# A change to a kernel

A Trainium2 kernel in Tile. Each change is traced through the code before it is run; then its result is given, and at the end why.

## The inputs

From the reference program:

~~~python
D_MODEL = 2048
BATCH = 1
SEQ = 256
DEPTH = 2
N_MIXERS = 2
N_A_LAYERS = (DEPTH + 1) // 2
N_B_LAYERS = DEPTH // 2
BRANCH_WIDTH = D_MODEL
SGU_CHUNK = 128
SGU_GROUPS = 16
SGU_GROUP_WIDTH = BRANCH_WIDTH // SGU_GROUPS
MOBA_HEADS = 16
MOBA_HEAD_DIM = BRANCH_WIDTH // MOBA_HEADS
MOBA_BLOCK = 256
MOBA_TOP_K = 3
MOBA_Q_CHUNK = 16
PLE_DIM = 256
LN_EPS = 1e-5
DEEPNORM_ALPHA = (2 * DEPTH) ** 0.25
DEEPNORM_BETA = (8 * DEPTH) ** -0.25
kernel_name = "hybrid_sgu_moba_deepnorm_ple"
_drawn_inputs = setup_inputs
def setup_inputs(seed: int = 0) -> dict:
    key = jax.random.key(seed)
    ks = jax.random.split(key, 14)
    D, W = D_MODEL, BRANCH_WIDTH
    f32 = jnp.float32
    x = jax.random.normal(ks[0], (BATCH, SEQ, D), f32)
    p = jax.random.normal(ks[1], (DEPTH, BATCH, SEQ, PLE_DIM), f32)
    w_in_a = jax.random.normal(ks[2], (N_A_LAYERS, D, 3 * W), f32) * D ** -0.5
    sgu_norm_g = 1.0 + 0.05 * jax.random.normal(ks[3], (N_A_LAYERS, W), f32)
    sgu_norm_b = 0.05 * jax.random.normal(ks[4], (N_A_LAYERS, W), f32)
    w_s = jax.random.normal(ks[5], (N_A_LAYERS, SGU_GROUPS, SGU_CHUNK, SGU_CHUNK), f32) * SGU_CHUNK ** -0.5
    b_s = 1.0 + 0.1 * jax.random.normal(ks[6], (N_A_LAYERS, SGU_GROUPS, SGU_CHUNK), f32)
    w_in_b = jax.random.normal(ks[7], (N_B_LAYERS, D, 4 * W), f32) * D ** -0.5
    w_out = jax.random.normal(ks[8], (DEPTH, W, D), f32) * (W ** -0.5 * DEEPNORM_BETA)
    ln_g = 1.0 + 0.05 * jax.random.normal(ks[9], (DEPTH, D), f32)
    ln_b = 0.05 * jax.random.normal(ks[10], (DEPTH, D), f32)
    w_ple_gate = jax.random.normal(ks[11], (DEPTH, D, D), f32) * D ** -0.5
    w_ple_proj = jax.random.normal(ks[12], (DEPTH, PLE_DIM, D), f32) * PLE_DIM ** -0.5
    return {"x": x, "p": p, "w_in_a": w_in_a, "sgu_norm_g": sgu_norm_g,
            "sgu_norm_b": sgu_norm_b, "w_s": w_s, "b_s": b_s, "w_in_b": w_in_b,
            "w_out": w_out, "ln_g": ln_g, "ln_b": ln_b,
            "w_ple_gate": w_ple_gate, "w_ple_proj": w_ple_proj}
def setup_inputs(seed=0):
    import zlib
    import numpy as np
    out = dict(_drawn_inputs(seed))
    spreads = {}
    factors = {'sgu_norm_g': 23.188, 'sgu_norm_b': 22.864, 'b_s': 5.06}
    for name, (base, spread) in spreads.items():
        noise = np.random.default_rng([zlib.crc32(name.encode()), seed]).standard_normal(out[name].shape)
        drawn = base * np.exp(spread * noise) if base else spread * noise
        out[name] = __import__('jax').numpy.asarray(drawn.astype(out[name].dtype))
    for name, factor in factors.items():
        out[name] = (out[name] * factor).astype(out[name].dtype)
    return out
~~~

## The kernel

This version passes the check below. Lines that stand in the diff are not repeated here, as marked.

~~~python
from contextlib import ExitStack
import concourse.bass as bass
import concourse.tile as tile
from concourse import mybir
from concourse._compat import with_exitstack
from concourse.masks import make_identity
F32 = mybir.dt.float32
F32R = mybir.dt.float32r
AF = mybir.ActivationFunctionType
ALU = mybir.AluOpType
P = 128
D = 2048
S = 256
KT = D // P
NM = S // P
NS = D // 512
PLE = 256
DEPTH = 2
EPS = 1e-5
ALPHA = (2 * DEPTH) ** 0.25
HD = 128
QK_SCALE = HD ** -0.5
MASKED = -3.0e38
AHEAD = 2
# ... lines 25 to 32 stand in the diff
def decoder_trunk(ctx: ExitStack, tc: tile.TileContext, xT, pT, wv_a, wu_a, wz_a, w_sT, b_s,
                  wv_b, wqkz_b, w_out, w_gate, w_proj, cols, out):
    nc = tc.nc
    consts = ctx.enter_context(tc.tile_pool(name="consts", bufs=1))
# ... lines 37 to 47 stand in the diff
        return t.rearrange("p (i s) -> p i s", i=2)
    def split(src, n="s", g=2):
        t = t4(n).rearrange("p (g h s) -> p g h s", g=g, h=2)
        src = src.rearrange("p (g s) -> p g s", g=g)
# ... lines 52 to 106 stand in the diff
    def tick():
        due = [t for t in later if t[0] <= 1]
# ... lines 109 to 152 stand in the diff
                    three(i, m, [n])
        else:
            for i in range(len(ks)):
# ... lines 156 to 161 stand in the diff
    xs = [None] * KT
    def load_x(k):
# ... lines 164 to 170 stand in the diff
            c = raw[:, i * S:(i + 1) * S]
            nc.sync.dma_start(c, xT[:, i, :])
            nc.scalar.activation(t[:, i, 0, :], c, AF.Copy)
            nc.vector.tensor_sub(t[:, i, 1, :], c, f32(t[:, i, 0, :]))
# ... lines 175 to 181 stand in the diff
        nc.sync.dma_start(raw, w_sT[:, c])
# ... lines 183 to 203 stand in the diff
        if k < 2:
            order = [(m, n) for n in range(NS) for m in range(NM)]
        elif k == KT - 1:
            order = [(m, n) for m in range(NM) for n in range(NS)]
# ... lines 208 to 417 stand in the diff
        banks = [[bank("y") for _ in range(2)] for _ in range(NM)]
        for c in range(KT // 2):
# ... lines 420 to 440 stand in the diff
        mx = small.tile([P, NM], F32, name="mx")
        sm = small.tile([P, NM], F32, name="sum")
        for m in range(NM):
            nc.vector.tensor_reduce(mx[:, m:m + 1], s[:, blocks[m]], axis=mybir.AxisListType.X, op=ALU.max)
        nc.vector.tensor_scalar(mx, mx, -QK_SCALE, None, op0=ALU.mult)
        for m in range(NM):
            nc.scalar.activation(s[:, blocks[m]], s[:, blocks[m]], AF.Exp, scale=QK_SCALE,
                                 bias=mx[:, m:m + 1], accum_out=sm[:, m:m + 1])
# ... lines 449 to 455 stand in the diff
            nc.tensor.transpose(tp[:, b * P:(b + 1) * P], s[:, b * P:(b + 1) * P], ident)
        p = t4("pb").rearrange("p (h s) -> p h s", h=2)
        nc.scalar.activation(p[:, 0, w3], tp[:, w3], AF.Copy)
# ... lines 459 to 486 stand in the diff
    import concourse.bacc as bacc
    from concourse.bass_utils import run_bass_kernel_spmd
    def lay(a):
        return np.ascontiguousarray(np.asarray(a))
    def by_column(w):
        w = np.asarray(w)
        return lay(w.reshape(w.shape[0] // P, P, w.shape[1] // P, P).transpose(2, 1, 0, 3)).reshape(
            w.shape[1] // P, P, -1)
    def by_half(w):
        w = np.asarray(w)
        return lay(w.reshape(w.shape[0] // (2 * P), 2, P, 2, D // 2).transpose(3, 0, 2, 1, 4)).reshape(
            2, w.shape[0] // (2 * P), P, D)
    x, p, w_in_a, w_in_b = (np.asarray(a) for a in (x, p, w_in_a, w_in_b))
    wa, wb = w_in_a[0], w_in_b[0]
    def tiles_of(a):
        a = np.asarray(a)
        return a.reshape(-1, KT, P).transpose(2, 0, 1)
    ln_g, ln_b = np.asarray(ln_g), np.asarray(ln_b)
    vecs = np.stack([np.asarray(sgu_norm_g)[0], np.asarray(sgu_norm_b)[0], ln_g[0], ln_b[0], ln_g[1], ln_b[1]])
    arrays = {
        "xT": lay(x[0].T.reshape(KT, P, S).transpose(1, 0, 2)),
        "pT": lay(p[:, 0].transpose(0, 2, 1).reshape(DEPTH, PLE // P, P, S).transpose(0, 2, 1, 3)),
        "wv_a": lay(wa[:, D:2 * D].reshape(KT, P, D)),
        "wu_a": by_column(wa[:, :D]),
        "wz_a": by_column(wa[:, 2 * D:]),
        "w_sT": lay(np.asarray(w_s)[0].transpose(2, 0, 1).reshape(P, KT * P)),
        "b_s": lay(np.asarray(b_s)[0].reshape(-1)),
        "wv_b": by_half(wb[:, 2 * D:3 * D]),
        "wqkz_b": by_column(np.concatenate([wb[:, :2 * D], wb[:, 3 * D:]], axis=1)),
        "w_out": np.stack([by_column(w) for w in np.asarray(w_out)]),
        "w_gate": np.stack([by_column(w) for w in np.asarray(w_ple_gate)]),
        "w_proj": np.stack([by_half(w)[:, 0] for w in np.asarray(w_ple_proj)]),
        "cols": lay(tiles_of(vecs)),
    }
    nc = bacc.Bacc("TRN2", target_bir_lowering=False, num_devices=1)
    args = [nc.dram_tensor(f"in_{k}", a.shape, mybir.dt.from_np(a.dtype), kind="ExternalInput").ap()
            for k, a in arrays.items()]
    o = nc.dram_tensor("out", (D, S), F32, kind="ExternalOutput").ap()
    with tile.TileContext(nc) as tc:
        decoder_trunk(tc, *args, o)
    r = run_bass_kernel_spmd(nc, [{f"in_{k}": a for k, a in arrays.items()}], core_ids=[0])
    return lay(r.results[0]["out"].T).reshape(1, S, D)
~~~

## The check

Each version is built for the chip and then run in the instruction-level simulator with its race detector on. The run must end, and the outputs must be finite and agree with the reference within bounds. A version can fail by a data race, a semaphore race, a deadlock, NaN or inf, wrong values, a read of memory that it has not written, or a refusal by the build. The simulator fills memory that was never written with NaN and refuses most reads of bytes that still belong to an earlier tile. Tile gives a tile its slot at its first write; tiles of one tag take their slots in the order in which the code first writes them, while other ready work may be reordered; a deadlock over slots is found when the kernel is built.

## Change 1, to the kernel above

~~~diff
--- before.py
+++ after.py
@@ -25,8 +25,9 @@
 PARTS = 2
 POOL_LO = (0, 1)
 WARM = 7
-NT4 = 21
-NT2 = 18
+NT4 = 20
+NR4 = 12
+NT2 = 5
 def f32(ap):
     return ap.bitcast(F32)
 @with_exitstack
@@ -37,11 +38,14 @@
     wpool = ctx.enter_context(tc.tile_pool(name="wpool", bufs=3))
     act = ctx.enter_context(tc.tile_pool(name="act", bufs=1))
     small = ctx.enter_context(tc.tile_pool(name="small", bufs=4))
+    dram = ctx.enter_context(tc.tile_pool(name="dram", bufs=1, space=bass.MemoryType.DRAM))
     psum = ctx.enter_context(tc.tile_pool(name="psum", bufs=8, space=bass.MemoryType.PSUM))
     def t2(name):
         return act.tile([P, 512], F32, name=name, tag="t2", bufs=NT2)
     def t4(name):
         return act.tile([P, 1024], F32R, name=name, tag="t4", bufs=NT4)
+    def r4(name):
+        return act.tile([P, NM, 512], F32, name=name, tag="r4", bufs=NR4)
     def bank(name):
         return psum.tile([P, 512], F32, name=name, tag="bank", bufs=8)
     def in2(t):
@@ -52,55 +56,67 @@
         nc.scalar.activation(t[:, :, 0, :], src, AF.Copy)
         nc.vector.tensor_sub(t[:, :, 1, :], src, f32(t[:, :, 0, :]))
         return t
-    def of_two(t):
-        return [t[:, i] for i in range(2)]
-    on_pool = set()
-    chunks = [wv_a[k] for k in range(KT)] + [wu_a[f] for f in range(KT)] + [wz_a[f] for f in range(KT)]
+    def by_blocks(w):
+        return [("p (b k c) -> p k b c", dict(b=4, k=4),
+                 w[4 * n:4 * n + 4, :, 512 * c:512 * c + 512].rearrange("b p e -> p b e"))
+                for n in range(NS) for c in range(4)]
+    def flat(src):
+        return [("", {}, src.rearrange("p (b e) -> p b e", b=4))]
+    chunks = []
+    for k in range(KT):
+        chunks += flat(wv_a[k])
+    chunks += by_blocks(wu_a) + by_blocks(wz_a)
     for i in range(DEPTH):
         if i == 1:
-            chunks += [wv_b[h, c] for h in range(2) for c in range(KT // 2)]
-            chunks += [wqkz_b[j * KT + h] for h in range(KT) for j in range(2)]
-            chunks += [wqkz_b[2 * KT + f] for f in range(KT)]
-        chunks += [w_out[i, f] for f in range(KT)]
-        chunks += [w_proj[i, h] for h in range(2)]
-        on_pool.update(len(chunks) + f for f in POOL_LO)
-        chunks += [w_gate[i, f] for f in range(KT)]
+            for h in range(2):
+                for c in range(KT // 2):
+                    chunks += flat(wv_b[h, c])
+            q, k = by_blocks(wqkz_b[0:KT]), by_blocks(wqkz_b[KT:2 * KT])
+            for n in range(NS):
+                chunks += q[4 * n:4 * n + 4] + k[4 * n:4 * n + 4]
+            chunks += by_blocks(wqkz_b[2 * KT:3 * KT])
+        chunks += by_blocks(w_out[i])
+        chunks += flat(w_proj[i, 0]) + flat(w_proj[i, 1])
+        chunks += by_blocks(w_gate[i])
     ready = []
     taken = [0]
     def load_weights():
-        src = chunks[len(ready)]
+        pat, kw, src = chunks[len(ready)]
         hi = wpool.tile([P, D], F32R, name="wh", tag="wh")
         lo = wpool.tile([P, D], F32R, name="wl", tag="wl")
         parts = 4 if len(ready) < 3 else PARTS
         n = D // parts
         for i in range(parts):
             c = slice(i * n, (i + 1) * n)
+            b = slice(i * 4 // parts, (i + 1) * 4 // parts)
             raw = wpool.tile([P, D // PARTS], F32, name="wr", tag="wr", bufs=4)[:, 0:n]
-            nc.sync.dma_start(raw, src[:, c])
+            nc.sync.dma_start(raw.rearrange("p (b e) -> p b e", b=4 // parts), src[:, b])
             nc.scalar.activation(hi[:, c], raw, AF.Copy)
-            (nc.gpsimd if len(ready) in on_pool else nc.vector).tensor_sub(lo[:, c], raw, f32(hi[:, c]))
-        ready.append((hi, lo))
+            nc.vector.tensor_sub(lo[:, c], raw, f32(hi[:, c]))
+        ready.append((pat, kw, hi, lo))
     def weights(ahead=AHEAD):
         while len(ready) < min(taken[0] + 1 + ahead, len(chunks)):
             load_weights()
         taken[0] += 1
-        hl, ready[taken[0] - 1] = ready[taken[0] - 1], None
-        return hl
+        w, ready[taken[0] - 1] = ready[taken[0] - 1], None
+        return w
     ident = consts.tile([P, P], F32, name="ident")
     make_identity(nc, ident)
-    ones = consts.tile([P, P], F32R, name="ones")
-    nc.gpsimd.memset(f32(ones), 1.0)
-    avg = consts.tile([P, P], F32R, name="avg")
-    nc.gpsimd.memset(f32(avg), 1.0 / D)
     half = consts.tile([P, NM], F32, name="half")
     nc.gpsimd.memset(half, -0.5)
-    col = consts.tile([P, 6, KT], F32, name="col")
-    nc.gpsimd.dma_start(col, cols)
+    colp = consts.tile([P, P], F32, name="colp")
+    nc.gpsimd.memset(colp, 0.0)
+    nc.gpsimd.dma_start(colp[:, 0:6 * KT].rearrange("p (i k) -> p i k", i=6), cols)
+    bsp = consts.tile([P, P], F32, name="bsp")
+    nc.gpsimd.memset(bsp, 0.0)
+    nc.gpsimd.dma_start(bsp[0:KT, :], b_s.rearrange("(g t) -> g t", t=P))
     causal = consts.tile([P, 3, P], F32, name="causal")
     nc.gpsimd.memset(causal, 0.0)
     for b in (0, 2):
         nc.gpsimd.affine_select(out=causal[:, b, :], in_=causal[:, b, :], pattern=[[-1, P]],
                                 compare_op=ALU.is_ge, fill=MASKED, base=0, channel_multiplier=1)
+    bsT = consts.tile([P, KT], F32, name="bsT")
+    vecs = dram.tile([6 * KT, P], F32, name="vecs")
     later = []
     def at(units, f, *args):
         later.append([units, f, args])
@@ -109,44 +125,42 @@
         later[:] = [[n - 1, f, a] for n, f, a in later if n > 1]
         for _, f, a in due:
             f(*a)
-    def column_units(n, xs, step=KT, joined=False):
-        ps = [bank("f") for _ in range(n)]
-        ws_ = []
-        for k0 in range(0, KT, step):
-            for u in range(n):
-                if k0 == 0:
-                    ws_.append([t.rearrange("p (k c) -> p k c", k=KT) for t in weights()])
-                wh, wl = ws_[u]
-                for k in range(k0, k0 + step):
-                    lh = (ps[u][:, 0:S], wl[:, k, :], xs[k][:, 0, :])
-                    if joined:
-                        ms = [(ps[u][:, 0:S], wh[:, k, :], xs[k][:, h, :]) for h in range(2)] + [lh]
-                    else:
-                        ms = [(ps[u], wh[:, k, :], xs[k].rearrange("p h s -> p (h s)"))]
-                        ms.insert(k < KT - 1, lh)
-                    for j, m in enumerate(ms):
-                        nc.tensor.matmul(*m, start=k == 0 and j == 0,
-                                         stop=k == KT - 1 and j == len(ms) - 1, skip_group_check=True)
-                if k0 + step == KT:
-                    tick()
-        return ps
-    def halves_sum(o, ps):
-        nc.scalar.activation(o, ps[:, 0:S], AF.Copy)
-        nc.vector.tensor_add(o, o, ps[:, S:2 * S])
+    def turn_vectors():
+        tp = bank("tv")
+        nc.tensor.transpose(tp[:, 0:P], colp, ident)
+        nc.tensor.transpose(tp[:, P:2 * P], bsp, ident)
+        t = t2("tv")
+        nc.scalar.activation(t[:, 0:2 * P], tp[:, 0:2 * P], AF.Copy)
+        nc.vector.tensor_copy(bsT, t[:, P:P + KT])
+        nc.gpsimd.dma_start(vecs, t[0:6 * KT, 0:P])
+    def gain_bias(i, n):
+        t = r4("gb")
+        for j in range(2):
+            v = vecs[(2 * i + j) * KT + 4 * n:(2 * i + j) * KT + 4 * n + 4, :].rearrange("k c -> (k c)")
+            nc.gpsimd.dma_start(t[:, j, :], v.partition_broadcast(P))
+        return t
     def row_unit(banks, ks, xs, order=None):
         NN = len(banks[0])
-        wh, wl = (t.rearrange("p (k n c) -> p k n c", k=len(ks), n=NN) for t in weights())
+        pat, kw, wh, wl = weights()
+        if pat:
+            wh, wl = ([w.rearrange(pat, **kw)[:, i] for i in range(len(ks))] for w in (wh, wl))
+            wh, wl = [[w] for w in wh], [[w] for w in wl]
+        else:
+            wh, wl = ([[w.rearrange("p (k n c) -> p k n c", k=len(ks), n=NN)[:, i, n] for n in range(NN)]
+                       for i in range(len(ks))] for w in (wh, wl))
         def three(i, m, ns):
             k = ks[i]
             c = slice(m * P, (m + 1) * P)
             xh, xl = xs[k][:, 0, c], xs[k][:, 1, c]
             first, last = k == 0, k == KT - 1
+            def o(n):
+                return banks[m][n].rearrange("p (b c) -> p b c", b=4) if pat else banks[m][n]
             for n in ns:
-                nc.tensor.matmul(banks[m][n], xh, wh[:, i, n, :], start=first, stop=False)
+                nc.tensor.matmul(o(n), xh, wh[i][n], start=first, stop=False)
             for n in ns:
-                nc.tensor.matmul(banks[m][n], xl, wh[:, i, n, :], start=False, stop=False)
+                nc.tensor.matmul(o(n), xl, wh[i][n], start=False, stop=False)
             for n in ns:
-                nc.tensor.matmul(banks[m][n], xh, wl[:, i, n, :], start=False, stop=last)
+                nc.tensor.matmul(o(n), xh, wl[i][n], start=False, stop=last)
         if order:
             for m, n in order:
                 for i in range(len(ks)):
@@ -156,6 +170,21 @@
                 for m in range(NM):
                     three(i, m, range(NN))
         tick()
+    both = [(m, 0) for m in range(NM)]
+    def row_slice(xs, name="y"):
+        banks = [[bank(name)] for _ in range(NM)]
+        for c in range(4):
+            row_unit(banks, range(4 * c, 4 * c + 4), xs, both if c == 3 else None)
+        return [b[0] for b in banks]
+    def turn(xs, j, rows, n="t"):
+        tp = bank("tp")
+        for u in range(2):
+            f = 2 * j + u
+            for m in range(NM):
+                nc.tensor.transpose(tp[:, u * S + m * P:u * S + (m + 1) * P],
+                                    rows[f // 4][:, m, (f % 4) * P:(f % 4 + 1) * P], ident)
+        t = split(tp, n)
+        xs[2 * j:2 * j + 2] = [t[:, u] for u in range(2)]
     warm = bank("warm")
     for _ in range(WARM):
         nc.tensor.matmul(warm[:, 0:P], ident, ident, start=True, stop=True)
@@ -164,7 +193,8 @@
         raw = t2("xr")
         if k:
             nc.sync.dma_start(in2(raw), xT[:, k:k + 2, :])
-            xs[k:k + 2] = of_two(split(raw, "x"))
+            t = split(raw, "x")
+            xs[k:k + 2] = [t[:, u] for u in range(2)]
             return
         t = t4("x").rearrange("p (k h s) -> p k h s", k=2, h=2)
         for i in range(2):
@@ -175,7 +205,7 @@
             xs[i] = t[:, i]
             if i == 0:
                 load_weights()
-    ws, bs, q4 = [None] * 4, [None] * 4, [None] * 4
+    ws = [None] * 4
     def load_mixing(j):
         raw = t2("wsr")
         c = slice(j * 512, (j + 1) * 512)
@@ -183,21 +213,13 @@
         nc.gpsimd.affine_select(out=raw, in_=raw, pattern=[[0, 4], [1, P]], compare_op=ALU.is_ge,
                                 fill=0.0, base=0, channel_multiplier=-1)
         ws[j] = split(raw, "ws", 4)
-        bs[j] = t2("bs")
-        nc.sync.dma_start(bs[j], b_s[c].partition_broadcast(P))
-    def mixing_bias(j):
-        rp = bank("rs")
-        rp4 = rp.rearrange("p (g t) -> p g t", g=4)
-        nc.tensor.matmul(rp4, ones, ws[j][:, :, 0, :], start=True, stop=False)
-        nc.tensor.matmul(rp4, ones, ws[j][:, :, 1, :], start=False, stop=True)
-        q4[j] = t2("q4")
-        for i in range(4):
-            c = slice(i * P, (i + 1) * P)
-            nc.vector.scalar_tensor_tensor(q4[j][:, c], rp[:, c], col[:, 1, 4 * j + i:4 * j + i + 1],
-                                           bs[j][:, c], op0=ALU.mult, op1=ALU.add)
     load_x(0)
+    at(3, turn_vectors)
     for j in range(4):
         at(5 + 2 * j, load_mixing, j)
+    vgb = [None] * NS
+    for n in range(NS):
+        at(12 + n, lambda n: vgb.__setitem__(n, gain_bias(0, n)), n)
     vb = [[bank("v") for _ in range(NS)] for _ in range(NM)]
     for k in range(KT):
         order = None
@@ -208,210 +230,169 @@
         row_unit(vb, (k,), xs, order)
         if k % 2 == 0 and k + 2 < KT:
             load_x(k + 2)
-    v = [[None] * NS for _ in range(NM)]
-    vst = small.tile([P, NM, NS, 6], F32, name="vst")
-    vmv = small.tile([P, NM, 2], F32, name="vmv")
-    vs = [[None] * NS for _ in range(NM)]
+    v = [r4("v") for n in range(NS)]
+    vst = small.tile([P, NM, NS, 6], F32, name="vst", bufs=1)
+    vmv = small.tile([P, NM, 2], F32, name="vmv", bufs=1)
     for m in range(NM):
         for n in range(NS):
-            v[m][n] = t2("v")
-            nc.scalar.activation(v[m][n], vb[m][n], AF.Gelu_apprx_tanh)
-            nc.vector.bn_stats(vst[:, m, n, :], v[m][n])
+            nc.scalar.activation(v[n][:, m, :], vb[m][n], AF.Gelu_apprx_tanh)
+            nc.vector.bn_stats(vst[:, m, n, :], v[n][:, m, :])
         nc.vector.bn_aggr(vmv[:, m, :], vst[:, m])
-    vrs = small.tile([P, NM], F32, name="vrs")
+    vrs = small.tile([P, NM], F32, name="vrs", bufs=1)
     nc.vector.tensor_scalar(vrs, vmv[:, :, 1], EPS, None, op0=ALU.add)
     nc.gpsimd.tensor_tensor(vrs, vrs, half, op=ALU.pow)
+    def normalise(r, gb, m, mean, rstd):
+        o = r[:, m, :]
+        nc.vector.scalar_tensor_tensor(o, o, mean, gb[:, 0, :], op0=ALU.subtract, op1=ALU.mult)
+        nc.vector.scalar_tensor_tensor(o, o, rstd, gb[:, 1, :], op0=ALU.mult, op1=ALU.add)
+    vs = [None] * (KT // 2)
     def norm_v(n):
         for m in range(NM):
-            nc.vector.tensor_scalar(v[m][n], v[m][n], vmv[:, m, 0:1], vrs[:, m:m + 1],
-                                    op0=ALU.subtract, op1=ALU.mult)
-            vs[m][n] = split(v[m][n], "vn", 1)[:, 0]
-    us = [None] * (KT // 2)
-    def spatial(f):
-        s = t2("s")
+            normalise(v[n], vgb[n], m, vmv[:, m, 0:1], vrs[:, m:m + 1])
         for i in range(2):
-            g = 2 * f + i
-            sp = bank("sp").rearrange("p (m h t) -> p m h t", m=NM, h=2)
+            t = t4("vs").rearrange("p (h m c) -> p h m c", h=2, m=NM)
+            src = v[n][:, :, i * 256:(i + 1) * 256]
+            nc.scalar.activation(t[:, 0], src, AF.Copy)
+            nc.vector.tensor_sub(t[:, 1], src, f32(t[:, 0]))
+            vs[2 * n + i] = t
+    us = [None] * NS
+    def spatial(j):
+        sp = bank("sp").rearrange("p (g m c) -> p g m c", g=2, m=NM)
+        for i in range(2):
+            g = 2 * j + i
             w = ws[g // 4][:, g % 4]
-            for m in range(NM):
-                vh, vl = (vs[m][g // 4][:, j, (g % 4) * P:(g % 4 + 1) * P] for j in range(2))
-                nc.tensor.matmul(sp[:, m], vh, w, start=True, stop=False, skip_group_check=True)
-                nc.tensor.matmul(sp[:, m, 0, :], vl, w[:, 0, :], start=False, stop=True,
-                                 skip_group_check=True)
-            q = q4[g // 4][:, (g % 4) * P:(g % 4 + 1) * P]
-            o = s[:, i * S:(i + 1) * S].rearrange("p (m t) -> p m t", m=NM)
-            nc.vector.scalar_tensor_tensor(o, sp[:, :, 0, :], col[:, 0, g:g + 1],
-                                           q[:, None, :].to_broadcast([P, NM, P]), op0=ALU.mult, op1=ALU.add)
-            nc.vector.scalar_tensor_tensor(o, sp[:, :, 1, :], col[:, 0, g:g + 1], o,
-                                           op0=ALU.mult, op1=ALU.add)
-        nc.vector.tensor_mul(us[f], us[f], s)
-    def feature_pairs(emit, xs, n=KT // 2, step=KT):
-        for j in range(n):
-            t = t2("fp")
-            first = column_units(2, xs, step) if step < KT and j == 0 else []
-            for i in range(2):
-                halves_sum(t[:, i * S:(i + 1) * S], first[i] if first else column_units(1, xs)[0])
-            emit(j, t)
+            vh, vl = (vs[j][:, h, :, i * P:(i + 1) * P] for h in range(2))
+            for a, (wt, vt) in enumerate(((w[:, 0, :], vh), (w[:, 0, :], vl), (w[:, 1, :], vh))):
+                nc.tensor.matmul(sp[:, i], wt, vt, start=a == 0, stop=a == 2, skip_group_check=True)
+        for i in range(2):
+            g = 2 * j + i
+            o = us[g // 4][:, :, (g % 4) * P:(g % 4 + 1) * P]
+            nc.vector.scalar_tensor_tensor(o, sp[:, i], bsT[:, g:g + 1], o, op0=ALU.add, op1=ALU.mult)
     for n in range(NS):
         at(2 * n + 1, norm_v, n)
-        at(2 * n + 2, mixing_bias, n)
-    for f in range(KT // 2):
-        at(2 * f + 5, spatial, f)
-    def gelu_u(j, t):
-        nc.scalar.activation(t, t, AF.Gelu_apprx_tanh)
-        us[j] = t
-    feature_pairs(gelu_u, xs)
-    def gated(o):
-        br = []
-        def emit(j, t):
-            nc.scalar.activation(t, t, AF.Silu)
-            nc.vector.tensor_mul(t, t, o[j])
-            br.extend(of_two(split(t, "b")))
-        feature_pairs(emit, xs)
+    for j in range(KT // 2):
+        at(2 * j + 6, spatial, j)
+    for n in range(NS):
+        y = row_slice(xs, "u")
+        us[n] = r4("u")
+        for m in range(NM):
+            nc.scalar.activation(us[n][:, m, :], y[m], AF.Gelu_apprx_tanh)
+    def gated(o, xs):
+        br = [None] * KT
+        for n in range(NS):
+            y = row_slice(xs, "z")
+            for m in range(NM):
+                t = t2("sz")
+                nc.scalar.activation(t, y[m], AF.Silu)
+                nc.vector.tensor_mul(o[n][:, m, :], o[n][:, m, :], t)
+            for i in range(2):
+                at(1 + i, turn, br, 2 * n + i, o, "b")
         return br
-    br = gated(us)
-    def after(i, br, R):
+    R = [None] * NS
+    def rows_of_x(n):
+        R[n] = r4("r")
+        raw = [t2("xq") for _ in range(2)]
+        for i in range(2):
+            nc.sync.dma_start(in2(raw[i]), xT[:, 4 * n + 2 * i:4 * n + 2 * i + 2, :])
+        for m in range(NM):
+            tp = bank("tx")
+            for f in range(4):
+                nc.tensor.transpose(tp[:, f * P:(f + 1) * P],
+                                    raw[f // 2][:, (f % 2) * S + m * P:(f % 2) * S + (m + 1) * P], ident)
+            nc.scalar.activation(R[n][:, m, :], tp, AF.Copy)
+    for n in range(NS):
+        at(4 * n + 4, rows_of_x, n)
+    br = gated(us, xs)
+    def after(i, br):
         ps_ = t2("pr")
         nc.sync.dma_start(in2(ps_), pT[i])
-        pk = of_two(split(ps_, "p"))
-        acc = t2("acc")
-        sd, sq = acc[:, 0:S], acc[:, S:2 * S]
-        def rows(f):
-            return R[f // 2][:, (f % 2) * S:(f % 2 + 1) * S]
-        acc0 = t2("acc0")
-        c0 = acc0[:, 0:S]
-        shift = acc0[:, S:2 * S]
-        H = KT // 2
-        def square(f, q):
-            nc.scalar.activation(q, rows(f), AF.Square)
-        def gather(f):
-            if f == 0:
-                square(f, sq)
-                nc.vector.tensor_copy(sd, rows(0))
-            else:
-                q = t2("q")[:, 0:S]
-                square(f, q)
-                nc.vector.tensor_add(sd, sd, rows(f))
-                nc.vector.tensor_add(sq, sq, q)
-        first = column_units(2, br, 8)
-        for f in range(H):
-            ps = first[f] if f < 2 else column_units(1, br)[0]
-            r = rows(f)
-            nc.vector.scalar_tensor_tensor(r, r, ALPHA, ps[:, 0:S], op0=ALU.mult, op1=ALU.add)
-            nc.vector.tensor_add(r, r, ps[:, S:2 * S])
-            if f == 1:
-                nc.vector.tensor_add(c0, rows(0), rows(1))
-            elif f:
-                nc.vector.tensor_add(c0, c0, rows(f))
-        ch = t4("ch")
-        nc.scalar.activation(ch[:, 0:S], c0, AF.Copy)
-        nc.vector.tensor_sub(ch[:, S:2 * S], c0, f32(ch[:, 0:S]))
-        for f in range(H, KT):
-            last = f == KT - 1
-            ps = column_units(1, br, joined=last)[0]
-            if f == H:
-                cb = bank("cb")
-                nc.tensor.matmul(cb[:, 0:S], avg, ch[:, 0:S], start=True, stop=False)
-                nc.tensor.matmul(cb[:, 0:S], avg, ch[:, S:2 * S], start=False, stop=True)
-                nc.scalar.activation(shift, cb[:, 0:S], AF.Copy, scale=2.0)
-            r = rows(f)
-            if f == H:
-                nc.vector.scalar_tensor_tensor(r, r, ALPHA, shift, op0=ALU.mult, op1=ALU.subtract)
-            nc.vector.tensor_add(r, r, ps[:, 0:S])
-            if not last:
-                nc.vector.tensor_add(r, r, ps[:, S:2 * S])
-                n = rows(f + 1)
-                nc.vector.scalar_tensor_tensor(n, n, ALPHA, shift, op0=ALU.mult, op1=ALU.subtract)
-                for o in ([f - H, f] if f < KT - 2 else [f - H, H - 1, f]):
-                    if o < H:
-                        nc.vector.tensor_sub(rows(o), rows(o), shift)
-                    gather(o)
-        q = t2("q")[:, 0:S]
-        square(KT - 1, q)
-        st, rb = bank("st"), bank("rb")
-        nc.tensor.matmul(st, f32(avg), acc, start=True, stop=False, skip_group_check=True)
-        nc.tensor.matmul(st[:, 0:S], f32(avg), rows(KT - 1), start=False, stop=False, skip_group_check=True)
-        nc.tensor.matmul(st[:, S:2 * S], f32(avg), q, start=False, stop=True, skip_group_check=True)
-        mv = t2("mv")
-        mu, var = mv[:, 0:S], mv[:, S:2 * S]
-        nc.scalar.activation(mu, st[:, 0:S], AF.Copy)
-        nc.scalar.activation(var, mu, AF.Square)
-        nc.vector.scalar_tensor_tensor(var, st[:, S:2 * S], EPS, var, op0=ALU.add, op1=ALU.subtract)
-        rv = small.tile([P, NM], F32, name="rv")
-        diag = t2("diag")[:, 0:S]
-        for m in range(NM):
-            c = slice(m * P, (m + 1) * P)
-            nc.vector.scalar_tensor_tensor(diag[:, c], var[:, c], 1.0, ident, op0=ALU.mult, op1=ALU.mult,
-                                           accum_out=rv[:, m:m + 1])
-        nc.vector.tensor_scalar(rv, rv, EPS, None, op0=ALU.max)
-        nc.gpsimd.tensor_tensor(rv, rv, half, op=ALU.pow)
-        for m in range(NM):
-            nc.vector.tensor_scalar(diag[:, m * P:(m + 1) * P], ident, rv[:, m:m + 1], None, op0=ALU.mult)
+        pk = split(ps_, "p")
+        st = small.tile([P, NM, NS, 6], F32, name="st")
+        mv = small.tile([P, NM, 2], F32, name="mv")
+        rs = small.tile([P, NM], F32, name="rs")
+        gb = [None] * NS
+        for n in range(NS):
+            at(2 + 3 * n, lambda n: gb.__setitem__(n, gain_bias(1 + i, n)), n)
+        for n in range(NS):
+            y = row_slice(br)
+            for m in range(NM):
+                r = R[n][:, m, :]
+                nc.vector.scalar_tensor_tensor(r, r, ALPHA, y[m], op0=ALU.mult, op1=ALU.add)
+                nc.vector.bn_stats(st[:, m, n, :], r)
+        for m in range(NM):
+            nc.vector.bn_aggr(mv[:, m, :], st[:, m])
+        nc.vector.tensor_scalar(rs, mv[:, :, 1], EPS, None, op0=ALU.add)
+        nc.gpsimd.tensor_tensor(rs, rs, half, op=ALU.pow)
         pp = []
         wp = []
-        def embed(j):
-            if j % 4 == 0:
-                wp[:] = [t.rearrange("p (k c) -> p k c", k=2) for t in weights(1 + j // 4)]
-            wh, wl = wp
+        def embed(n, m):
+            if m == 0:
+                pp.append(r4("pp"))
+                if n % 2 == 0:
+                    wp[:] = [t.rearrange("p (k n c) -> p k n c", k=2, n=2) for t in weights(1 + n // 2)[2:]]
             ps = bank("pp")
-            for u in range(2):
-                o = ps[:, u * S:(u + 1) * S]
-                c = slice(((2 * j + u) % 8) * P, ((2 * j + u) % 8 + 1) * P)
-                for k in range(2):
-                    nc.tensor.matmul(o, wh[:, k, c], pk[k][:, 0, :], start=k == 0, stop=False)
-                    nc.tensor.matmul(o, wh[:, k, c], pk[k][:, 1, :], start=False, stop=False)
-                    nc.tensor.matmul(o, wl[:, k, c], pk[k][:, 0, :], start=False, stop=k == 1)
-            pp.append(t2("pp"))
-            nc.scalar.activation(pp[j], ps, AF.Copy)
-        for j in range(5):
-            embed(j)
-        nc.tensor.matmul(rb[:, 0:S], f32(ones), diag, start=True, stop=True)
-        rstd = rb[:, 0:S]
-        gcol, bcol = col[:, 2 + 2 * i], col[:, 3 + 2 * i]
-        xn = []
-        def norm_pair(j):
-            r2 = in2(R[j])
-            nc.vector.tensor_sub(r2, r2, mu[:, None, :].to_broadcast([P, 2, S]))
-            t = t4("xn").rearrange("p (g h s) -> p g h s", g=2, h=2)
-            for u in range(2):
-                k = 2 * j + u
-                g, b = gcol[:, k:k + 1], bcol[:, k:k + 1]
-                nc.vector.scalar_tensor_tensor(r2[:, u, :], r2[:, u, :], g, rstd, op0=ALU.mult, op1=ALU.mult)
-                nc.scalar.activation(t[:, u, 0, :], r2[:, u, :], AF.Identity, bias=b)
-                nc.vector.scalar_tensor_tensor(t[:, u, 1, :], r2[:, u, :], b, f32(t[:, u, 0, :]),
-                                               op0=ALU.add, op1=ALU.subtract)
-            xn.extend(of_two(t))
-        for j in range(KT // 2):
-            norm_pair(j)
-            if len(pp) < KT // 2:
-                embed(len(pp))
-        xo = []
-        def emit(j, t):
-            nc.scalar.activation(t, t, AF.Sigmoid)
-            nc.vector.tensor_mul(t, t, pp[j])
-            for u in range(2):
-                finish(2 * j + u, t[:, u * S:(u + 1) * S])
-            if i < DEPTH - 1:
-                xo.extend(of_two(split(R[j], "x2")))
-        def finish(f, t):
-            r = rows(f)
-            nc.vector.scalar_tensor_tensor(r, r, bcol[:, f:f + 1], t, op0=ALU.add, op1=ALU.add)
-            if i == DEPTH - 1:
-                nc.sync.dma_start(out[f * P:(f + 1) * P, :], r)
-        if i < DEPTH - 1:
-            feature_pairs(emit, xn, step=4)
-            return xo
-        feature_pairs(emit, xn, KT // 2 - 1, 4)
-        for f in (KT - 2, KT - 1):
-            ps = column_units(1, xn, joined=True)[0][:, 0:S]
-            t = t2("sg")[:, 0:S]
-            nc.scalar.activation(t, ps, AF.Sigmoid)
-            nc.vector.tensor_mul(t, t, pp[f // 2][:, (f % 2) * S:(f % 2 + 1) * S])
-            finish(f, t)
-    x0 = [t2("x0") for _ in range(KT // 2)]
-    for j in range(KT // 2):
-        nc.sync.dma_start(in2(x0[j]), xT[:, 2 * j:2 * j + 2, :])
-    xs = after(0, br, x0)
+            c = slice(m * P, (m + 1) * P)
+            for k in range(2):
+                xh, xl = pk[:, k, 0, c], pk[:, k, 1, c]
+                nc.tensor.matmul(ps, xh, wp[0][:, k, n % 2, :], start=k == 0, stop=False)
+                nc.tensor.matmul(ps, xl, wp[0][:, k, n % 2, :], start=False, stop=False)
+                nc.tensor.matmul(ps, xh, wp[1][:, k, n % 2, :], start=False, stop=k == 1)
+            nc.scalar.activation(pp[n][:, m, :], ps, AF.Copy)
+        xn = [None] * KT
+        def norm_slice(n):
+            for m in range(NM):
+                normalise(R[n], gb[n], m, mv[:, m, 0:1], rs[:, m:m + 1])
+        units = [(n, m) for n in range(NS) for m in range(NM)]
+        for u in units[:5]:
+            embed(*u)
+        for n in range(2):
+            norm_slice(n)
+            turn(xn, 2 * n, R, "xn")
+            turn(xn, 2 * n + 1, R, "xn")
+            if n == 0:
+                for u in units[5:]:
+                    embed(*u)
+        def rest(n):
+            norm_slice(n)
+            turn(xn, 2 * n, R, "xn")
+            turn(xn, 2 * n + 1, R, "xn")
+        at(1, rest, 2)
+        at(2, rest, 3)
+        xo = [None] * KT
+        for n in range(NS):
+            y = row_slice(xn, "g")
+            last = i == DEPTH - 1
+            for m in range(NM):
+                parts = 2 if last and n == NS - 1 else 1
+                w = 512 // parts
+                t = t2("sg")
+                for h in range(parts):
+                    c = slice(h * w, (h + 1) * w)
+                    r = R[n][:, m, c]
+                    nc.scalar.activation(t[:, c], y[m][:, c], AF.Sigmoid)
+                    nc.vector.tensor_mul(t[:, c], t[:, c], pp[n][:, m, c])
+                    nc.vector.tensor_add(r, r, t[:, c])
+            for h in range(2):
+                if not last:
+                    at(1 + h, turn, xo, 2 * n + h, R, "x2")
+                elif n < NS - 1:
+                    at(1 + h, store, 2 * n + h)
+                else:
+                    store(2 * n + h)
+        return xo
+    def store(j):
+        tp = bank("to")
+        for u in range(2):
+            f = 2 * j + u
+            for m in range(NM):
+                nc.tensor.transpose(tp[:, u * S + m * P:u * S + (m + 1) * P],
+                                    R[f // 4][:, m, (f % 4) * P:(f % 4 + 1) * P], ident)
+        t = t2("o")
+        nc.scalar.activation(t, tp, AF.Copy)
+        for u in range(2):
+            f = 2 * j + u
+            nc.sync.dma_start(out[f * P:(f + 1) * P, :], t[:, u * S:(u + 1) * S])
+    xs = after(0, br)
     vk = [[None] * NS for _ in range(NM)]
     order = [(m, n) for m in range(NM) for n in range(2)]
     for h in range(2):
@@ -420,21 +401,28 @@
             row_unit(banks, (2 * c, 2 * c + 1), xs, order if c == KT // 2 - 1 else None)
         for m, n in order:
             vk[m][2 * h + n] = split(banks[m][n], "vk", 1)[:, 0]
-    oT = [None] * (KT // 2)
+    o = [None] * NS
     blocks = (slice(0, P), slice(P, 3 * P))
     w3 = slice(0, 3 * P)
+    def head(h, q, k):
+        c = slice((h % 4) * HD, (h % 4 + 1) * HD)
+        tp = bank("tq")
+        for j, r in enumerate((q, k)):
+            for m in range(NM):
+                nc.tensor.transpose(tp[:, j * S + m * P:j * S + (m + 1) * P], r[:, m, c], ident)
+        at(1, scores, h, split(tp, "qk"))
     def scores(h, qk):
         qh, ql = qk[:, 0, 0, :], qk[:, 0, 1, :]
         kh, kl = qk[:, 1, 0, :], qk[:, 1, 1, :]
         c0, c1 = slice(0, P), slice(P, S)
         sc = bank("sc")
-        o = sc.rearrange("p (a b) -> p a b", b=P)[:, 0:4:3, :]
-        nc.tensor.matmul(o, qh[:, c0], qk[:, 1, :, c0], start=True, stop=False, skip_group_check=True)
+        t = sc.rearrange("p (a b) -> p a b", b=P)[:, 0:4:3, :]
+        nc.tensor.matmul(t, qh[:, c0], qk[:, 1, :, c0], start=True, stop=False, skip_group_check=True)
         nc.tensor.matmul(sc[:, c0], ql[:, c0], kh[:, c0], start=False, stop=True, skip_group_check=True)
-        o = sc[:, blocks[1]]
-        nc.tensor.matmul(o, qh[:, c1], kh, start=True, stop=False, skip_group_check=True)
-        nc.tensor.matmul(o, qh[:, c1], kl, start=False, stop=False, skip_group_check=True)
-        nc.tensor.matmul(o, ql[:, c1], kh, start=False, stop=True, skip_group_check=True)
+        t = sc[:, blocks[1]]
+        nc.tensor.matmul(t, qh[:, c1], kh, start=True, stop=False, skip_group_check=True)
+        nc.tensor.matmul(t, qh[:, c1], kl, start=False, stop=False, skip_group_check=True)
+        nc.tensor.matmul(t, ql[:, c1], kh, start=False, stop=True, skip_group_check=True)
         s = t2("sm")
         nc.vector.tensor_add(s[:, w3], sc[:, w3], causal.rearrange("p a b -> p (a b)"))
         nc.vector.tensor_add(s[:, c0], s[:, c0], sc[:, 3 * P:4 * P])
@@ -449,7 +437,7 @@
         nc.vector.reciprocal(sm, sm)
         for m in range(NM):
             nc.vector.tensor_scalar(s[:, blocks[m]], s[:, blocks[m]], sm[:, m:m + 1], None, op0=ALU.mult)
-        at(2, probs, h, s)
+        at(1, probs, h, s)
     def probs(h, s):
         tp = bank("pt")
         for b in range(3):
@@ -459,28 +447,27 @@
         nc.vector.tensor_sub(p[:, 1, w3], tp[:, w3], f32(p[:, 0, w3]))
         at(1, values, h, p)
     def values(h, p):
-        ov = bank("ov")
+        ov = bank("ov").rearrange("p (a c) -> p a c", c=P)
         hc = slice((h % 4) * HD, (h % 4 + 1) * HD)
-        c0, c1 = slice(0, S), slice(2 * P, 3 * P)
-        steps = ((0, c0, 0, p[:, 0, c0]), (0, c0, 0, p[:, 1, c0]), (0, c0, 1, p[:, 0, c0]),
-                 (1, slice(P, 3 * P), 0, p[:, :, c1]), (1, slice(P, S), 1, p[:, 0, c1]))
-        for j, (m, n, a, b) in enumerate(steps):
-            nc.tensor.matmul(ov[:, n], vk[m][h // 4][:, a, hc], b, start=j == 0, stop=j == 4,
-                             skip_group_check=True)
-        if h % 2 == 0:
-            oT[h // 2] = t2("o")
-        o = oT[h // 2][:, (h % 2) * S:(h % 2 + 1) * S]
-        nc.scalar.activation(o, ov[:, 0:S], AF.Copy)
-        nc.vector.tensor_add(o[:, P:S], o[:, P:S], ov[:, S:3 * P])
-    def head(h, t):
-        at(1, scores, h, split(t, "qk"))
-    for h in range(KT):
-        t = t2("qk")
-        for j in range(2):
-            halves_sum(t[:, j * S:(j + 1) * S], column_units(1, xs)[0])
-        head(h, t)
-    br = gated(oT)
-    after(1, br, x0)
+        for m, bs in ((0, (0,)), (1, (1, 2))):
+            steps = [(b, x, y) for b in bs for x, y in ((0, 0), (0, 1), (1, 0))]
+            for a, (b, x, y) in enumerate(steps):
+                nc.tensor.matmul(ov[:, m], p[:, x, b * P:(b + 1) * P], vk[b // 2][h // 4][:, y, hc],
+                                 start=a == 0, stop=a == len(steps) - 1, skip_group_check=True)
+        if h % 4 == 0:
+            o[h // 4] = r4("o")
+        nc.scalar.activation(o[h // 4][:, :, hc], ov[:, 0:NM], AF.Copy)
+    for n in range(NS):
+        rows = []
+        for _ in range(2):
+            y = row_slice(xs, "qk")
+            rows.append(r4("qk"))
+            for m in range(NM):
+                nc.scalar.activation(rows[-1][:, m, :], y[m], AF.Copy)
+        for h in range(4):
+            at(1 + 2 * h, head, 4 * n + h, *rows)
+    br = gated(o, xs)
+    after(1, br)
 def kernel(x, p, w_in_a, sgu_norm_g, sgu_norm_b, w_s, b_s, w_in_b, w_out, ln_g, ln_b,
            w_ple_gate, w_ple_proj):
     import numpy as np
~~~

### Trace

1. Hunks in diff order.
 - Constants: NT4 21→20, NR4=12 new, NT2 18→5.
 - Pools and helpers: a DRAM pool, and tag `r4` ([P, 2, 512] F32, 4 KiB).
 - Chunk list: tuples with a pattern; `by_blocks` gives four column blocks by four k tiles.
 - `weights()` returns four items; gpsimd no longer takes any `lo`.
 - Consts: `ones`, `avg`, `col` go; `colp`, `bsp`, `bsT` and the DRAM tile `vecs` come.
 - `column_units` goes; `turn_vectors` (bank, t2, `vecs`) and `gain_bias` (r4) come.
 - `row_unit`, `row_slice`, `turn`: banks, t4.
 - Mixing: `mixing_bias` goes; `at(3, turn_vectors)` and four `at(12 + n, ...)` come.
 - v phase, u phase, `gated`, `after`, heads: rows in `r4`, features by transposes.

2. Space, since it grew. `wpool`: wh and wl 3 × 8192 each = 49152, wr 4 × 4096 = 16384, together 65536. t4 is 20 × 4096 = 81920, r4 is 12 × 4096 = 49152, t2 is 5 × 2048 = 10240. Sum 206848. Consts: 512 (ident) + 32 (half, padded) + 512 + 512 + 1536 + 64 = 3168. Small: vst 192, vmv 32, vrs 32, st 768, and mv, rs, mx, sum at 128 each, about 1536. Total 211552 against about 208 KiB (the Trainium skill's SBUF page: 224 KiB active less 16 KiB of scratch). It fits by a little over 1 KiB.

3. Chunks against consumers. The v phase takes 16 flat chunks, one per k. u takes 16 from `by_blocks(wu_a)`, four per `row_slice`, and z the same. The block view "p (b k c) -> p k b c" at index i gives [P, 4, 128], matched by `o(n)` viewed as [P, 4, 128]. q and k chunks interleave four and four, as the two `row_slice` calls in the head loop take them. `w_proj` chunks come after `w_out` and before `w_gate`; `embed` takes them at n = 0 and 2. Counts agree.

4. `turn_vectors` operands. `colp` is zeroed whole, then 6·16 = 96 columns are loaded; `bsp` is zeroed whole, then rows 0..15 are loaded. Transposing gives row i·16+k holding vector i, tile k, and `t[:, P:P + KT]` holding b_s by position and group. `vecs` is [96, 128] and receives `t[0:96, 0:128]`. All bytes are written before they are read, and the DRAM tile carries the dependency. Values and shapes close.

5. When does `turn_vectors` run, and does it have a bank? `tick` picks entries with `t[0] <= 1` and lowers the others. `at(3, turn_vectors)` is 3 at the first tick, 2 at the second, 1 at the third, so it fires at the end of `row_unit` for k = 2. Its first write is `nc.tensor.transpose(tp[:, 0:P], colp, ident)` into `bank("tv")`.

6. Banks held at that point. The tag "bank" has bufs=8, and the PSUM page gives 8 banks of 2 KiB. `vb = [[bank("v") for _ in range(NS)] for _ in range(NM)]` is 4 × 2 = 8 tiles. At k = 0 the order lists all eight (m, n), each with `start=first`, so all eight are first written in trip 0. `warm` is the only earlier tile and is done before the last of the eight takes its slot. Each vb bank is accumulated for k = 0..15 and read only by `nc.scalar.activation(v[n][:, m, :], vb[m][n], AF.Gelu_apprx_tanh)` after the loop. From k = 0 until those reads all eight slots are owned, so `tv` can get a slot only after a Gelu has read a bank, which needs that bank's matmul for k = 15.

7. Can the remaining matmuls pass the waiting transpose? Ready work may be reordered, so the transpose alone could sink behind k = 3..15. The question is whether anything that k = 3..15 needs is behind `tv`. `turn_vectors` also takes `t = t2("tv")`, first written by `nc.scalar.activation(t[:, 0:2 * P], tp[:, 0:2 * P], AF.Copy)`, which needs the transposes.
 In code order t2's first writes are: xr of `load_x(0)`, xr of `load_x(2)` (after the k = 0 unit), then `tv` (inside the k = 2 unit's tick), then xr of `load_x(4)`, called after that unit because `k % 2 == 0 and k + 2 < KT`.
 Tiles of one tag are first written in code order, so the DMA into xr for x[4], x[5] comes after the copy into `tv`'s t2. Five t2 slots do not help: the order, not the count, blocks it.

8. The cycle. Matmuls of k = 4 read `xs[4]`, split from xr of `load_x(4)`. That xr waits for the first write of `t2("tv")`. That write waits for the transposes into `bank("tv")`. They wait for a release of a vb bank. The release waits for a Gelu, which waits for the k = 15 matmul and so, through the accumulation in each bank, for k = 4. Nothing breaks it: no vb bank is read early.

9. Does a second path exist? `gain_bias` is due at ticks 12..15, also inside the v phase. It first writes r4 tiles from `vecs`, which `turn_vectors` fills. The `v` tiles are r4 tiles first written by the Gelus, later in code order. Thus the Gelus wait for the `gain_bias` writes, these for `vecs`, this for the transposes, and these for a bank the Gelus release. Also closed, independent of t2.

10. The remaining places, briefly. r4 elsewhere: vgb 4, v 4, u 4 make 12; R's four follow the release of vgb and v. In `after`, R 4, gb 4, pp 4 make 12 once `us` or `o` has been turned. In the head loop R 4, o 4 and at most four q/k rows fit. t4: x 8, ws 4, vs 8 make 20; "b" tiles start after the last `spatial` at tick 20. These close.

11. Deferred calls by tick. `spatial(j)` fires at 2j+6: j = 0 at tick 6 uses `us[0]`, set after tick 4; j = 6 at 18 uses `us[3]`, set after 16; j = 7 at 20 precedes the multiply of `o[0]`. The last `turn` of `gated` fires at ticks 1 and 2 of `after`, before c = 3 reads br[12..15]. `rest` for slices 2 and 3 fires at ticks 1 and 2, before c = 2 and c = 3. Names are set before they are read.

12. PSUM accumulation in `spatial`: two groups share a bank, but each finishes before the next group's `start`, and the columns are disjoint. The PSUM page's warning concerns groups open at once, so it does not apply. `values` is alike, m = 0 finishing before m = 1.

13. Weighing. The rest of the rewrite is consistent in shapes, values and slot counts; the narrow space total fits. The fault is certain on every schedule: a ninth live bank is requested during the v phase, and both the t2 order and the r4 order make the release of any of the eight depend on it. It is met while slots are assigned, when the kernel is built, before any value is computed. The forecast is a deadlock over slots.

Verdict before the run: it deadlocks (chance of passing: 4 in 100).

### Result

The version deadlocked.

~~~text
DeadlockException: Deadlock detected!
Tile tv_270 (needed by I-271, InstMatmult from kernel.py::130) is waiting for a slot of tag 'bank' of pool 'psum' (bufs=8); all of that tag's slots are held by v_129, v_130, v_131, v_132, v_133, v_134, v_135, v_136.
Tile wh_361 (needed by I-365, InstActivation from kernel.py::94) is waiting for a slot of tag 'wh' (without tag= or offset=, a tile's tag is its name) of pool 'wpool' (bufs=3); all of that tag's slots are held by wh_236, wh_282, wh_316.
Tile wr_442 (needed by I-443, InstDMACopy from kernel.py::93) is waiting for a slot of tag 'wr' (without tag= or offset=, a tile's tag is its name) of pool 'wpool' (bufs=4); all of that tag's slots are held by wr_363, wr_367, wr_397, wr_401.
If the tiles on a line above must be live at the same time, raise bufs= for their tag or give some of them another tag.
  line 512, in kernel: with tile.TileContext(nc) as tc:
~~~

## Trying a fix

Steps 5 to 9 found it: tv_270 is the `bank("tv")` of `turn_vectors`, and v_129 to v_136 are the eight `vb` banks. The wh and wr lines follow from the stalled matmuls. The transposes must precede the v banks, so `at(3, turn_vectors)` alone is at fault.

~~~diff
--- before.py
+++ after.py
@@ -215,5 +215,5 @@
         ws[j] = split(raw, "ws", 4)
     load_x(0)
-    at(3, turn_vectors)
+    turn_vectors()
     for j in range(4):
         at(5 + 2 * j, load_mixing, j)
~~~

`tv` is now first written before any `vb` bank, and its copy needs only the second t2 slot, so its bank is free before the v phase fills all eight. `vecs` is then filled before the `gain_bias` reads at ticks 12 to 15, which closes the r4 path as well. No tile or byte is added. The risk is a fault hidden by the deadlock, in later slot orders, the space margin of a little over 1 KiB, or values. Chance of passing: 86 in 100.

The patched version passed the check.

The run confirms that `turn_vectors()` before the v phase ends the deadlock and that no other fault stops this check; the patched version was not run on a chip. It cures the fault, giving up only the deferral of the transposes to the third tick. "The transposes must precede the v banks" is too strong: they could also follow the v Gelus, if the four gain loads moved behind them too.

## Why change 1 failed

The rule that decides the case is the stated one for slots: a tag's tiles are first written in code order, and a slot returns only after its tile's last use. The kernel before the change kept to it, since the deferred calls of its v phase were the four `load_mixing`, which take t2 and t4 tiles; `mixing_bias`, which takes a bank, was registered after the v Gelus.

On a chip. The build stops while the instructions are being ordered, so no program exists and nothing reaches a chip.

The trace in hindsight. Steps 5 to 8 hold and decided it. The message names the wait of `tv` for a v bank; the links back through t2 (steps 7 and 8) and through r4 (step 9) follow from the code. In the patched version the `gain_bias` tiles are still first written ahead of the v tiles in r4, and it passes: that order is harmless once `vecs` can be filled without a v bank.

The passing run shares the buffer sizes, chunk order, block views and the remaining ticks with the failing version, so it settles the doubts about space, counts, shapes and deferred calls in steps 2 to 4 and 10 to 12.

To carry over. When a deferred call is added to a phase whose accumulators own every slot of a PSUM tag, count its own bank, and ask whether anything that must run before one of those slots returns depends on the call. That can be a remaining load or a read that frees an accumulator, if it first writes a tile after the call in the code order of a shared tag, or if it needs what the call writes.
